# A change to a kernel

A Trainium2 kernel in Tile. Each change is traced through the code before it is run; then its result is given, and at the end why.

## The inputs

From the reference program:

~~~python
D_MODEL = 1024
BATCH = 1
SEQ = 256
DEPTH = 4
N_MIXERS = 3
HEAD_DIM = 64
ROT_DIM = HEAD_DIM // 4
ROPE_THETA = 500000.0
NORM_EPS = 1e-6
D_FF = 4 * D_MODEL
DIFF_HEADS = D_MODEL // (2 * HEAD_DIM)
DIFF_QK_WIDTH = DIFF_HEADS * 2 * HEAD_DIM
DIFF_V_DIM = 2 * HEAD_DIM
DIFF_IN = 2 * DIFF_QK_WIDTH + DIFF_HEADS * DIFF_V_DIM
DENSE_Q_BLOCK = 128
MOBA_HEADS = D_MODEL // HEAD_DIM
MOBA_BLOCK = 256
MOBA_TOPK = 3
MOBA_Q_CHUNK = 32
MOBA_IN = 3 * MOBA_HEADS * HEAD_DIM
SWA_HEADS = D_MODEL // HEAD_DIM
SWA_KV_HEADS = SWA_HEADS // 8
SWA_WINDOW = 128
SWA_Q_BLOCK = SWA_WINDOW
SWA_IN = (SWA_HEADS + 2 * SWA_KV_HEADS) * HEAD_DIM
N_DIFF = (DEPTH + 2) // 3
N_MOBA = (DEPTH + 1) // 3
N_SWA = DEPTH // 3
kernel_name = "hybrid_diff_moba_swa_sink_trunk"
_drawn_inputs = setup_inputs
def setup_inputs(seed: int = 0) -> dict:
    key = jax.random.key(seed)
    ks = jax.random.split(key, 24)
    f32 = jnp.float32
    nrm = lambda k, shape, scale: jax.random.normal(k, shape, f32) * scale
    x = jax.random.normal(ks[0], (BATCH, SEQ, D_MODEL), f32)
    positions = jnp.broadcast_to(jnp.arange(SEQ, dtype=jnp.int32)[None, :], (BATCH, SEQ))
    return {
        "x": x,
        "positions": positions,
        "attn_norm_g": 1.0 + nrm(ks[1], (DEPTH, D_MODEL), 0.02),
        "mlp_norm_g": 1.0 + nrm(ks[2], (DEPTH, D_MODEL), 0.02),
        "diff_w_in": nrm(ks[3], (N_DIFF, D_MODEL, DIFF_IN), D_MODEL ** -0.5),
        "diff_w_out": nrm(ks[4], (N_DIFF, DIFF_HEADS * DIFF_V_DIM, D_MODEL), (DIFF_HEADS * DIFF_V_DIM) ** -0.5),
        "diff_lam_q1": nrm(ks[5], (N_DIFF, HEAD_DIM), 0.1),
        "diff_lam_k1": nrm(ks[6], (N_DIFF, HEAD_DIM), 0.1),
        "diff_lam_q2": nrm(ks[7], (N_DIFF, HEAD_DIM), 0.1),
        "diff_lam_k2": nrm(ks[8], (N_DIFF, HEAD_DIM), 0.1),
        "diff_subln_g": 1.0 + nrm(ks[9], (N_DIFF, DIFF_V_DIM), 0.02),
        "moba_w_in": nrm(ks[10], (N_MOBA, D_MODEL, MOBA_IN), D_MODEL ** -0.5),
        "moba_w_out": nrm(ks[11], (N_MOBA, MOBA_HEADS * HEAD_DIM, D_MODEL), (MOBA_HEADS * HEAD_DIM) ** -0.5),
        "swa_w_in": nrm(ks[12], (N_SWA, D_MODEL, SWA_IN), D_MODEL ** -0.5),
        "swa_b_in": nrm(ks[13], (N_SWA, SWA_IN), 0.02),
        "swa_sinks": nrm(ks[14], (N_SWA, SWA_HEADS), 0.5),
        "swa_w_out": nrm(ks[15], (N_SWA, SWA_HEADS * HEAD_DIM, D_MODEL), (SWA_HEADS * HEAD_DIM) ** -0.5),
        "mlp_w_up": nrm(ks[16], (DEPTH, D_MODEL, D_FF), D_MODEL ** -0.5),
        "mlp_w_down": nrm(ks[17], (DEPTH, D_FF, D_MODEL), 0.5 * D_FF ** -0.5),
        "final_norm_g": 1.0 + nrm(ks[18], (D_MODEL,), 0.02),
    }
def setup_inputs(seed=0):
    import zlib
    import numpy as np
    out = dict(_drawn_inputs(seed))
    spreads = {}
    factors = {'mlp_norm_g': 3.19,
     'diff_subln_g': 3.591,
     'swa_b_in': 24.706,
     'swa_sinks': 20.581,
     'final_norm_g': 8.299}
    for name, (base, spread) in spreads.items():
        noise = np.random.default_rng([zlib.crc32(name.encode()), seed]).standard_normal(out[name].shape)
        drawn = base * np.exp(spread * noise) if base else spread * noise
        out[name] = __import__('jax').numpy.asarray(drawn.astype(out[name].dtype))
    for name, factor in factors.items():
        out[name] = (out[name] * factor).astype(out[name].dtype)
    return out
~~~

## The kernel

This version passes the check below.

~~~python
import math
from contextlib import ExitStack
import numpy as np
import concourse.bass as bass
import concourse.tile as tile
from concourse import mybir
from concourse._compat import with_exitstack
from concourse.masks import make_identity
F32 = mybir.dt.float32
F32R = mybir.dt.float32r
I32 = mybir.dt.int32
AF = mybir.ActivationFunctionType
OP = mybir.AluOpType
AX = mybir.AxisListType
P = 128
D = 1024
S = 256
NT = S // P
DEPTH = 4
FF = 4096
HD = 64
EPS = 1e-6
THETA = 500000.0
NEG = -1.0e38
LOOK = 3
def f(ap):
    return ap.bitcast(F32)
@with_exitstack
def trunk(ctx: ExitStack, tc: tile.TileContext, xT, positions, ang, mng, diff_w_in, diff_w_out,
          lq1, lk1, lq2, lk2, subg, moba_w_in, moba_w_out, swa_w_in, swa_b_in, swa_sinks,
          swa_w_out, w_up, w_down, fng, outT):
    nc = tc.nc
    V, A, G, T = nc.vector, nc.scalar, nc.gpsimd, nc.tensor
    cst = ctx.enter_context(tc.tile_pool(name="cst", bufs=1))
    sb = ctx.enter_context(tc.tile_pool(name="sb", bufs=2))
    ps = ctx.enter_context(tc.tile_pool(name="ps", bufs=4, space=bass.MemoryType.PSUM))
    def bank(tag, name):
        return ps.tile([P, 512], F32, tag=tag, name=name, bufs=4)
    todo, staged = [], []
    def piece(*loads):
        todo.append(loads)
    def stage():
        i = len(staged)
        raw = sb.tile([P, 2048], F32, tag="raw", name=f"raw{i}", bufs=3)
        for dst, src in todo[i]:
            nc.sync.dma_start(dst(raw), src)
        hi = sb.tile([P, 2048], F32R, tag="whi", name=f"whi{i}", bufs=4)
        lo = sb.tile([P, 2048], F32R, tag="wlo", name=f"wlo{i}", bufs=4)
        for h in range(2):
            s = slice(h * 1024, (h + 1) * 1024)
            A.activation(hi[:, s], raw[:, s], AF.Copy)
            V.tensor_tensor(lo[:, s], raw[:, s], f(hi[:, s]), op=OP.subtract)
        staged.append((hi, lo))
    used = [0]
    def take():
        i = used[0]
        used[0] += 1
        while len(staged) < min(len(todo), i + LOOK + 1):
            stage()
        return staged[i]
    def r3(n):
        return lambda t: t.rearrange("p (a b) -> p a b", a=n)
    def in_piece(w, kh, cols):
        wv = w.rearrange("(a p) c -> p a c", p=P)
        loads, at = [], 0
        for c0, n in cols:
            loads.append((
                lambda t, at=at, n=n: r3(4)(t)[:, :, at:at + n],
                wv[:, 4 * kh:4 * kh + 4, c0:c0 + n],
            ))
            at += n
        assert at == 512
        piece(*loads)
    def row_piece(w, g):
        piece((r3(2), w[256 * g:256 * g + 256, :].rearrange("(a p) c -> p a c", p=P)))
    def list_pieces():
        for i in range(DEPTH):
            mixer, slot = i % 3, i // 3
            if mixer == 2:
                wi = swa_w_in[slot]
                piece((r3(8), wi[:, 1024:1280].rearrange("(a p) c -> p a c", p=P)))
                for c in range(2):
                    for kh in range(2):
                        in_piece(wi, kh, [(256 * c, 256), (512 + 256 * c, 256)])
                wo = swa_w_out[slot].rearrange("(h b p) c -> h p b c", h=2, p=HD)
                for g in range(4):
                    piece(*[
                        (lambda t, h=h: r3(2)(t)[HD * h:HD * h + HD], wo[h, :, 2 * g:2 * g + 2, :])
                        for h in range(2)
                    ])
            else:
                wi = (diff_w_in if mixer == 0 else moba_w_in)[slot]
                for c in (0, "v", 1, 2, "v", 3):
                    for kh in range(2):
                        if c == "v":
                            v0 = 2048 + 512 * sum(1 for x in order_v if x == (i, 0))
                            in_piece(wi, kh, [(v0, 512)])
                        else:
                            in_piece(wi, kh, [(256 * c, 256), (1024 + 256 * c, 256)])
                    if c == "v":
                        order_v.append((i, 0))
                wo = (diff_w_out if mixer == 0 else moba_w_out)[slot]
                for g in range(4):
                    row_piece(wo, g)
            for g in range(16):
                piece((r3(8), w_up[i, :, 256 * g:256 * g + 256].rearrange("(a p) c -> p a c", p=P)))
                if g > 0:
                    row_piece(w_down[i], g - 1)
            row_piece(w_down[i], 15)
    order_v = []
    list_pieces()
    hT = [cst.tile([P, 512], F32, name=f"hT{j}") for j in range(4)]
    xv = xT.rearrange("(b p) t -> p b t", p=P)
    for j in range(4):
        nc.scalar.dma_start(r3(2)(hT[j]), xv[:, 2 * j:2 * j + 2, :])
    gn = cst.tile([P, 3 * DEPTH * 8], F32, name="gn")
    gv = gn[:, :].rearrange("p (k l b) -> p k l b", k=3, l=DEPTH)
    nc.scalar.dma_start(gv[:, 0], ang)
    nc.scalar.dma_start(gv[:, 1], mng)
    nc.scalar.dma_start(gv[:, 2, 0], fng)
    ident = cst.tile([P, P], F32, name="ident")
    make_identity(nc, ident)
    ones = cst.tile([P, 1], F32, name="ones")
    G.memset(ones, 1.0)
    causal = cst.tile([P, 3, P], F32, name="causal")
    band = cst.tile([P, 3, P], F32, name="band")
    for m in (causal, band):
        G.memset(m, 0.0)
        for j in (0, 2):
            G.affine_select(out=m[:, j, :], in_=m[:, j, :], compare_op=OP.is_ge, fill=NEG, base=0,
                            pattern=[[-1, P]], channel_multiplier=1)
    G.affine_select(out=band[:, 1, :], in_=band[:, 1, :], compare_op=OP.is_gt, fill=NEG, base=0,
                    pattern=[[1, P]], channel_multiplier=-1)
    def bcast(dram, n):
        return bass.AP(tensor=dram.tensor, offset=dram.offset, ap=[[0, P], [1, n]])
    posi = cst.tile([P, NT], I32, name="posi")
    nc.scalar.dma_start(posi, positions)
    posf = cst.tile([P, NT], F32, name="posf")
    V.tensor_copy(posf, posi)
    inv = np.float32(THETA) ** (-np.arange(0, 16, 2, dtype=np.float32) / np.float32(16))
    invt = cst.tile([P, NT, 8], F32, name="invt")
    for j in range(8):
        G.memset(invt[:, :, j:j + 1], float(inv[j]))
    an = cst.tile([P, NT, 8], F32, name="an")
    V.tensor_tensor(an, invt, posf[:, :, None].to_broadcast([P, NT, 8]), op=OP.mult)
    MAGIC = 12582912.0
    def nearest(src, period):
        q = cst.tile([P, NT, 8], F32, name="q")
        V.tensor_scalar(q, src, 1.0 / period, None, op0=OP.mult)
        V.tensor_scalar(q, q, MAGIC, None, op0=OP.add)
        V.tensor_scalar(q, q, -MAGIC, None, op0=OP.add)
        return q
    def cut(x, bits):
        m, e = math.frexp(x)
        return math.ldexp(math.floor(m * 2 ** bits), e - bits)
    big = 128.0 * math.pi
    n1 = nearest(an, big)
    rest = big
    for _ in range(3):
        c = cut(rest, 8)
        rest -= c
        V.scalar_tensor_tensor(an, n1, -c, an, op0=OP.mult, op1=OP.add)
    an_lo = cst.tile([P, NT, 8], F32, name="an_lo")
    V.tensor_scalar(an_lo, n1, -rest, None, op0=OP.mult)
    n2 = nearest(an, 2.0 * math.pi)
    rest = 2.0 * math.pi
    c = cut(rest, 16)
    rest -= c
    V.scalar_tensor_tensor(an, n2, -c, an, op0=OP.mult, op1=OP.add)
    V.scalar_tensor_tensor(an_lo, n2, -rest, an_lo, op0=OP.mult, op1=OP.add)
    V.tensor_tensor(an, an, an_lo, op=OP.add)
    PI = 3.1415925
    V.tensor_scalar(an, an, PI, -PI, op0=OP.min, op1=OP.max)
    cc = cst.tile([P, NT, 16], F32, name="cc")
    sn = cst.tile([P, NT, 8], F32, name="sn")
    nsn = cst.tile([P, NT, 8], F32, name="nsn")
    ab = cst.tile([P, NT, 8], F32, name="ab")
    V.scalar_tensor_tensor(ab, an, -1.0, an, op0=OP.mult, op1=OP.max)
    V.tensor_scalar(ab, ab, -1.0, math.pi / 2, op0=OP.mult, op1=OP.add)
    A.activation(sn, an, AF.Sin)
    A.activation(cc[:, :, 0:8], ab, AF.Sin)
    V.tensor_copy(cc[:, :, 8:16], cc[:, :, 0:8])
    V.tensor_scalar(nsn, sn, -1.0, None, op0=OP.mult)
    lam_init = [0.8 - 0.6 * math.exp(-0.3 * i) for i in (0, 3)]
    lv = cst.tile([P, 4, 2, HD], F32, name="lv")
    for j, t in enumerate((lq1, lk1, lq2, lk2)):
        nc.scalar.dma_start(lv[:, j], bass.AP(tensor=t.tensor, offset=t.offset, ap=[[0, P], [HD, 2], [1, HD]]))
    lp = cst.tile([P, 2, 2, HD], F32, name="lp")
    V.tensor_tensor(lp, lv[:, 0::2], lv[:, 1::2], op=OP.mult)
    ls = cst.tile([P, 2, 2], F32, name="ls")
    V.tensor_reduce(ls, lp, axis=AX.X, op=OP.add)
    A.activation(ls, ls, AF.Exp)
    nlam = cst.tile([P, 2], F32, name="nlam")
    V.tensor_tensor(nlam, ls[:, 1], ls[:, 0], op=OP.subtract)
    for s in range(2):
        V.tensor_scalar(nlam[:, s:s + 1], nlam[:, s:s + 1], -lam_init[s], None, op0=OP.add)
    sg = cst.tile([P, 2], F32, name="sg")
    nc.scalar.dma_start(sg, subg)
    for s in range(2):
        V.tensor_scalar(sg[:, s:s + 1], sg[:, s:s + 1], 1.0 - lam_init[s], None, op0=OP.mult)
    sink = cst.tile([P, 16], F32, name="sink")
    nc.scalar.dma_start(sink, bcast(swa_sinks, 16))
    nsink = cst.tile([P, 16], F32, name="nsink")
    V.tensor_scalar(nsink, sink, -1.0, None, op0=OP.mult)
    bias = cst.tile([P, 1280], F32, name="bias")
    nc.scalar.dma_start(bias, bcast(swa_b_in, 1280))
    def rsqrt(y, x, n):
        t = sb.tile([P, n], F32, tag=f"nw{n}", name="nw")
        V.tensor_scalar(y.bitcast(I32), x.bitcast(I32), -0.5, 1597463007.0, op0=OP.mult, op1=OP.add)
        for _ in range(3):
            V.tensor_tensor(t, y, y, op=OP.mult)
            V.scalar_tensor_tensor(t, t, -0.5, x, op0=OP.mult, op1=OP.mult)
            V.scalar_tensor_tensor(y, t, 1.5, y, op0=OP.add, op1=OP.mult)
    class Normed:
        pass
    def new_norm(gain):
        n = Normed()
        n.gain, n.hi, n.lo, n.acc = gain, [], [], None
        return n
    def norm_part(n, j):
        hi = sb.tile([P, 512], F32R, tag=f"hghi{j}", name=f"hghi{j}", bufs=1)
        lo = sb.tile([P, 512], F32R, tag=f"hglo{j}", name=f"hglo{j}", bufs=1)
        for b in range(2):
            s = slice(256 * b, 256 * b + 256)
            g = n.gain[:, 2 * j + b:2 * j + b + 1]
            A.activation(hi[:, s], hT[j][:, s], AF.Copy, scale=g)
            V.scalar_tensor_tensor(lo[:, s], hT[j][:, s], g, f(hi[:, s]), op0=OP.mult, op1=OP.subtract)
        n.hi.append(hi)
        n.lo.append(lo)
        norm_sum(n, j)
    def norm_sum(n, j):
        sq = sb.tile([P, 512], F32, tag="relu", name="sq")
        A.activation(sq, hT[j], AF.Square)
        if j == 0:
            n.acc = sq
        else:
            acc = sb.tile([P, 512], F32, tag="u", name="acc2")
            V.tensor_tensor(acc, n.acc, sq, op=OP.add)
            n.acc = acc
    def norm_factor(n):
        p = bank("wk", "p_sum")
        for t in range(NT):
            for b in range(2):
                T.matmul(p[:, t:t + 1], n.acc[:, 256 * b + P * t:256 * b + P * t + P], ones,
                         start=(b == 0), stop=(b == 1))
        x = sb.tile([P, NT], F32, tag="nx", name="nx")
        V.tensor_scalar(x, p[:, 0:NT], 1.0 / D, EPS, op0=OP.mult, op1=OP.add)
        r = sb.tile([P, NT], F32, tag="nr", name="nr")
        rsqrt(r, x, NT)
        return r
    def along(col):
        p = bank("wk", "p_row")
        for t in range(NT):
            T.matmul(p[:, P * t:P * t + P], col[:, t:t + 1].to_broadcast([P, P]), ident,
                     start=True, stop=True)
        row = sb.tile([P, S], F32, tag="row", name="row")
        V.tensor_copy(row, p[:, :S])
        return row
    def mm3(out, lh, ll, rh, rl, start, stop, **kw):
        T.matmul(out, lh, rh, start=start, stop=False, **kw)
        T.matmul(out, lh, rl, start=False, stop=False, **kw)
        T.matmul(out, ll, rh, start=False, stop=stop, **kw)
    def proj(n, widths):
        width, pieces = widths
        parts = [take() for _ in range(pieces)]
        kb = 8 // pieces
        out = []
        for t in range(NT):
            p = bank("acc", "p_in")
            for k in range(8):
                hi, lo = (r3(kb)(x)[:, k % kb, :] for x in parts[k // kb])
                s = slice(256 * (k % 2) + P * t, 256 * (k % 2) + P * t + P)
                ah, al = n.hi[k // 2][:, s], n.lo[k // 2][:, s]
                T.matmul(p[:, :width], ah, hi, start=(k == 0), stop=False)
                T.matmul(p[:, :width], ah, lo, start=False, stop=False)
                T.matmul(p[:, :width], al, hi, start=False, stop=(k == 7))
            out.append(p)
        return out
    def rope(x, nsub):
        ta = sb.tile([P, NT, nsub, 16], F32, tag="ropea", name="ropea")
        tb = sb.tile([P, NT, nsub, 16], F32, tag="ropeb", name="ropeb")
        V.tensor_tensor(ta, x[:, :, :, 0:16], cc[:, :, None, :].to_broadcast([P, NT, nsub, 16]), op=OP.mult)
        V.tensor_tensor(tb[:, :, :, 0:8], x[:, :, :, 8:16],
                        nsn[:, :, None, :].to_broadcast([P, NT, nsub, 8]), op=OP.mult)
        V.tensor_tensor(tb[:, :, :, 8:16], x[:, :, :, 0:8],
                        sn[:, :, None, :].to_broadcast([P, NT, nsub, 8]), op=OP.mult)
        V.tensor_tensor(x[:, :, :, 0:16], ta, tb, op=OP.add)
    def scores(q, k, mask, sinks):
        p = bank("wk", "p_s")
        T.matmul(p[:, 0:P], q(0), k(1), start=True, stop=True)
        T.matmul(p[:, P:3 * P], q(1), k(2), start=True, stop=True)
        ns = sb.tile([P, 3 * P], F32, tag="ns", name="ns", bufs=2)
        nm = sb.tile([P, NT], F32, tag="nm", name="nm", bufs=4)
        l = sb.tile([P, NT], F32, tag="l", name="l", bufs=4)
        e = sb.tile([P, 3 * P], F32, tag="e", name="e", bufs=4)
        mk = mask[:, :, :].rearrange("p a b -> p (a b)")
        for t in range(NT):
            s = slice(0, P) if t == 0 else slice(P, 3 * P)
            V.tensor_tensor_reduce(ns[:, s], p[:, s], mk[:, s], op0=OP.add, op1=OP.min, scale=-1.0,
                                   scalar=3.0e38 if sinks is None else sinks[1], accum_out=nm[:, t:t + 1])
            A.activation(e[:, s], ns[:, s], AF.Exp, bias=nm[:, t:t + 1], scale=-1.0, accum_out=l[:, t:t + 1])
        if sinks is not None:
            es = sb.tile([P, NT], F32, tag="es", name="es", bufs=2)
            A.activation(es, nm, AF.Exp, bias=sinks[0])
            V.tensor_tensor(l, l, es, op=OP.add)
        return e, l
    def transposed(e):
        p = bank("wk", "p_t")
        for j in range(3):
            T.transpose(p[:, P * j:P * j + P], e[:, P * j:P * j + P], ident)
        t = sb.tile([P, 3 * P], F32, tag="et", name="et", bufs=3)
        A.activation(t, p[:, :3 * P], AF.Copy)
        return t
    def times_v(o, et, v):
        T.matmul(o(0), et[:, 0:P], v(0), start=True, stop=True)
        T.matmul(o(1), et[:, P:2 * P], v(0), start=True, stop=False)
        T.matmul(o(1), et[:, 2 * P:3 * P], v(1), start=False, stop=True)
    pair = []
    def out_part(o, gain, b):
        p = bank("wk", "p_o")
        for t in range(NT):
            T.transpose(p[:, P * t:P * t + P], o[:, t, :], ident)
        if b % 2 == 0:
            pair[:] = [sb.tile([P, 512], F32R, tag=f"u{x}", name=f"o{x}", bufs=4) for x in "hl"]
        hi, lo = (x[:, S * (b % 2):S * (b % 2) + S] for x in pair)
        if gain is None:
            A.activation(hi, p[:, :S], AF.Copy)
            V.tensor_tensor(lo, p[:, :S], f(hi), op=OP.subtract)
        else:
            A.activation(hi, p[:, :S], AF.Copy, scale=gain)
            V.scalar_tensor_tensor(lo, p[:, :S], gain, f(hi), op0=OP.mult, op1=OP.subtract)
        return hi, lo
    def diff_block(slot, q, k, v, b):
        e, l = [], []
        for c in range(2):
            x, y = scores(lambda t, c=c: q(c, t), lambda n, c=c: k(c, n), causal, None)
            e.append(x)
            l.append(y)
        c2 = sb.tile([P, NT], F32, tag="c2", name="c2")
        V.reciprocal(c2, l[1])
        V.scalar_tensor_tensor(c2, c2, nlam[:, slot:slot + 1], l[0], op0=OP.mult, op1=OP.mult)
        for t in range(NT):
            s = slice(0, P) if t == 0 else slice(P, 3 * P)
            V.scalar_tensor_tensor(e[0][:, s], e[1][:, s], c2[:, t:t + 1], e[0][:, s], op0=OP.mult, op1=OP.add)
        et = transposed(e[0])
        p = bank("wk", "p_av")
        times_v(lambda t: p[:, P * t:P * t + P], et, v)
        ss = sb.tile([P, NT], F32, tag="ss", name="ss")
        junk = sb.tile([P, P], F32, tag="junk", name="junk")
        for t in range(NT):
            A.activation(junk, p[:, P * t:P * t + P], AF.Square, accum_out=ss[:, t:t + 1])
        rl = sb.tile([P, NT], F32, tag="rl", name="rl")
        V.reciprocal(rl, l[0])
        V.scalar_tensor_tensor(ss, ss, 1.0 / P, rl, op0=OP.mult, op1=OP.mult)
        V.tensor_tensor(ss, ss, rl, op=OP.mult)
        V.tensor_scalar(ss, ss, EPS, None, op0=OP.add)
        y = sb.tile([P, NT], F32, tag="ry", name="ry")
        rsqrt(y, ss, NT)
        V.tensor_tensor(y, y, rl, op=OP.mult)
        o = sb.tile([P, NT, P], F32, tag="o", name="o")
        for t in range(NT):
            A.activation(o[:, t, :], p[:, P * t:P * t + P], AF.Copy, scale=y[:, t:t + 1])
        return out_part(o, sg[:, slot:slot + 1], b)
    def head_block(q, k, v, mask, sinks, b):
        p = bank("wk", "p_av")
        pv = p[:, :2 * P].rearrange("p (t h e) -> p t h e", t=NT, h=2)
        rl = sb.tile([P, NT, 2], F32, tag="rl2", name="rl2")
        ets = []
        for c in range(2):
            e, l = scores(lambda t, c=c: q(c, t), lambda n, c=c: k(c, n), mask, None if sinks is None else sinks[c])
            V.reciprocal(rl[:, :, c], l)
            ets.append(transposed(e))
        for c in range(2):
            times_v(lambda t, c=c: pv[:, t, c, :], ets[c], lambda n, c=c: v(c, n))
        o = sb.tile([P, NT, P], F32, tag="o", name="o")
        V.tensor_tensor(o[:, :, :].rearrange("p t (h e) -> p t h e", h=2), pv,
                        rl[:, :, :, None].to_broadcast([P, NT, 2, HD]), op=OP.mult)
        return out_part(o, None, b)
    def turn(dst, src, t, blocks, scale):
        p = bank("wk", "p_qk")
        n = len(blocks)
        for j, blk in enumerate(blocks):
            T.transpose(p[:, P * j:P * j + P], blk, ident)
        for d, lo, hi, sc in dst:
            A.activation(d[:, :, P * t:P * t + P], p[:, P * lo:P * hi].rearrange("p (b m) -> p b m", m=P),
                         AF.Copy, scale=sc)
    def mixer_layer(i, n):
        mixer, slot = i % 3, i // 3
        r = norm_factor(n)
        parts = []
        if mixer == 2:
            p = proj(n, (256, 1))
            kv = sb.tile([P, NT, 256], F32, tag="kv", name="kv", bufs=1)
            for t in range(NT):
                V.scalar_tensor_tensor(kv[:, t, :], p[t][:, :256], r[:, t:t + 1], bias[:, 1024:1280],
                                       op0=OP.mult, op1=OP.add)
            rope(kv[:, :, 0:P].rearrange("p t (s e) -> p t s e", e=HD), 2)
            kT = sb.tile([P, 1, S], F32, tag="kTs", name="kTs", bufs=1)
            for t in range(NT):
                turn([(kT, 0, 1, 1.0)], None, t, [kv[:, t, 0:P]], None)
            for c in range(2):
                p = proj(n, (512, 2))
                qn = sb.tile([P, NT, 512], F32, tag="qn", name="qn")
                for t in range(NT):
                    for h in range(2):
                        s = slice(256 * h, 256 * h + 256)
                        o = qn[:, t, :].rearrange("p (b h e) -> p b h e", h=2, e=HD)[:, :, h, :]
                        bs = bias[:, 512 * h + 256 * c:512 * h + 256 * c + 256]
                        V.scalar_tensor_tensor(o, p[t][:, s].rearrange("p (b e) -> p b e", e=HD), r[:, t:t + 1],
                                               bs.rearrange("p (b e) -> p b e", e=HD), op0=OP.mult, op1=OP.add)
                rope(qn[:, :, :].rearrange("p t (s e) -> p t s e", e=HD), 8)
                qT = sb.tile([P, 4, S], F32, tag="qT", name="qTs")
                for t in range(NT):
                    turn([(qT, 0, 4, 0.125)], None, t, [qn[:, t, P * b:P * b + P] for b in range(4)], None)
                for b in range(4):
                    h = 4 * c + b
                    parts.append(head_block(
                        lambda s, t, b=b, qT=qT: qT[HD * s:HD * s + HD, b, P * t:P * t + P],
                        lambda s, m: kT[HD * s:HD * s + HD, 0, 0:P * m],
                        lambda s, m: kv[:, m, P + HD * s:P + HD * s + HD],
                        band,
                        [(sink[:, h + 8 * s:h + 8 * s + 1], nsink[:, h + 8 * s:h + 8 * s + 1]) for s in range(2)],
                        h,
                    ))
        else:
            v = sb.tile([P, NT, 1024], F32, tag="v", name="v", bufs=1)
            vdone = 0
            waiting = []
            for c in (0, "v", 1, 2, "v", 3):
                p = proj(n, (512, 2))
                if c == "v":
                    for t in range(NT):
                        A.activation(v[:, t, 512 * vdone:512 * vdone + 512], p[t], AF.Copy, scale=r[:, t:t + 1])
                    vdone += 1
                else:
                    qk = sb.tile([P, NT, 512], F32, tag="qn", name="qk")
                    for t in range(NT):
                        A.activation(qk[:, t, :], p[t], AF.Copy, scale=r[:, t:t + 1])
                    rope(qk[:, :, :].rearrange("p t (s e) -> p t s e", e=HD), 8)
                    qT = sb.tile([P, 2, S], F32, tag="qT", name="qT")
                    kT = sb.tile([P, 2, S], F32, tag="kT", name="kT")
                    for t in range(NT):
                        turn([(qT, 0, 2, 0.125), (kT, 2, 4, 1.0)], None, t,
                             [qk[:, t, P * b:P * b + P] for b in range(4)], None)
                    waiting.append((c, qT, kT))
                while waiting and waiting[0][0] < 2 * vdone:
                    c0, qT, kT = waiting.pop(0)
                    for b in range(2):
                        q = lambda s, t, b=b, qT=qT: qT[HD * s:HD * s + HD, b, P * t:P * t + P]
                        k = lambda s, m, b=b, kT=kT: kT[HD * s:HD * s + HD, b, 0:P * m]
                        h = 2 * c0 + b
                        if mixer == 0:
                            parts.append(diff_block(slot, q, k, lambda m, h=h: v[:, m, P * h:P * h + P], h))
                        else:
                            parts.append(head_block(
                                q, k, lambda s, m, h=h: v[:, m, P * h + HD * s:P * h + HD * s + HD], causal, None, h))
        return parts
    class Down:
        def __init__(self):
            self.banks = [bank("acc", f"p_d{j}") for j in range(4)]
        def add(self, ins, first, last):
            hi, lo = (r3(2)(x) for x in take())
            for j in range(4):
                for b in range(2):
                    d = 2 * j + b
                    for a in range(2):
                        ih, il = ins[a]
                        mm3(self.banks[j][:, 256 * b:256 * b + 256], hi[:, a, P * d:P * d + P],
                            lo[:, a, P * d:P * d + P], ih, il,
                            start=(first and a == 0 and b == 0), stop=(last and a == 1),
                            skip_group_check=True)
    def mlp(i, n):
        r = norm_factor(n)
        r2 = sb.tile([P, NT], F32, tag="r2", name="r2")
        V.tensor_tensor(r2, r, r, op=OP.mult)
        row = along(r2)
        down = Down()
        pend = None
        for g in range(16):
            hi, lo = (r3(8)(x) for x in take())
            p = bank("wk", "p_up")
            for b in range(2):
                for k in range(8):
                    s = slice(256 * (k % 2), 256 * (k % 2) + 256)
                    mm3(p[:, 256 * b:256 * b + 256], hi[:, k, P * b:P * b + P], lo[:, k, P * b:P * b + P],
                        n.hi[k // 2][:, s], n.lo[k // 2][:, s], start=(k == 0), stop=(k == 7))
            t = sb.tile([P, 512], F32, tag="relu", name="relu")
            A.activation(t, p, AF.Relu)
            u = sb.tile([P, 512], F32, tag="u", name="u")
            V.tensor_tensor(u, t, t, op=OP.mult)
            uh = sb.tile([P, 512], F32R, tag="uh", name="uh", bufs=4)
            ul = sb.tile([P, 512], F32R, tag="ul", name="ul", bufs=4)
            A.activation(uh, u, AF.Copy)
            V.tensor_tensor(ul, u, f(uh), op=OP.subtract)
            ins = [(uh[:, 256 * a:256 * a + 256], ul[:, 256 * a:256 * a + 256]) for a in range(2)]
            if g > 0:
                down.add(pend, g == 1, False)
            pend = ins
        down.add(pend, False, True)
        return down, row
    n = new_norm(gv[:, 0, 0, :])
    for j in range(4):
        norm_part(n, j)
    for i in range(DEPTH):
        parts = mixer_layer(i, n)
        out = Down()
        for g in range(4):
            out.add(parts[2 * g:2 * g + 2], g == 0, g == 3)
        n = new_norm(gv[:, 1, i, :])
        for j in range(4):
            V.tensor_tensor(hT[j], out.banks[j], hT[j], op=OP.add)
            norm_part(n, j)
        down, row = mlp(i, n)
        if i + 1 < DEPTH:
            n = new_norm(gv[:, 0, i + 1, :])
        else:
            n = new_norm(None)
        for j in range(4):
            t = sb.tile([P, 512], F32, tag="u", name="y")
            V.tensor_tensor(r3(2)(t), r3(2)(down.banks[j]), row[:, None, :].to_broadcast([P, 2, S]), op=OP.mult)
            V.tensor_tensor(hT[j], t, hT[j], op=OP.add)
            if i + 1 < DEPTH:
                norm_part(n, j)
            else:
                norm_sum(n, j)
    row = along(norm_factor(n))
    ov = outT.rearrange("(b p) t -> p b t", p=P)
    for j in range(4):
        t = sb.tile([P, 512], F32, tag="u", name="y")
        for b in range(2):
            s = slice(256 * b, 256 * b + 256)
            V.scalar_tensor_tensor(t[:, s], hT[j][:, s], gv[:, 2, 0, 2 * j + b:2 * j + b + 1], row,
                                   op0=OP.mult, op1=OP.mult)
        nc.sync.dma_start(ov[:, 2 * j:2 * j + 2, :], r3(2)(t))
def kernel(**inputs):
    import concourse.bacc as bacc
    from concourse.bass_utils import run_bass_kernel_spmd
    def arr(name):
        return np.asarray(inputs[name])
    def blocks(g):
        return np.ascontiguousarray(np.moveaxis(g.reshape(*g.shape[:-1], 8, P), -1, 0))
    given = {
        "xT": np.ascontiguousarray(arr("x")[0].T),
        "positions": np.ascontiguousarray(arr("positions")[0].reshape(NT, P).T),
        "ang": blocks(arr("attn_norm_g")),
        "mng": blocks(arr("mlp_norm_g")),
        "diff_w_in": arr("diff_w_in"),
        "diff_w_out": arr("diff_w_out"),
        "lq1": arr("diff_lam_q1"),
        "lk1": arr("diff_lam_k1"),
        "lq2": arr("diff_lam_q2"),
        "lk2": arr("diff_lam_k2"),
        "subg": np.ascontiguousarray(arr("diff_subln_g").T),
        "moba_w_in": arr("moba_w_in"),
        "moba_w_out": arr("moba_w_out"),
        "swa_w_in": arr("swa_w_in"),
        "swa_b_in": arr("swa_b_in"),
        "swa_sinks": arr("swa_sinks"),
        "swa_w_out": arr("swa_w_out"),
        "w_up": arr("mlp_w_up"),
        "w_down": arr("mlp_w_down"),
        "fng": blocks(arr("final_norm_g")),
    }
    nc = bacc.Bacc("TRN2", target_bir_lowering=False, num_devices=1)
    arrays, args = {}, []
    for name, a in given.items():
        a = np.ascontiguousarray(a)
        arrays[f"in_{name}"] = a
        args.append(nc.dram_tensor(f"in_{name}", a.shape, mybir.dt.from_np(a.dtype), kind="ExternalInput").ap())
    args.append(nc.dram_tensor("out_T", (D, S), F32, kind="ExternalOutput").ap())
    with tile.TileContext(nc) as tc:
        trunk(tc, *args)
    res = run_bass_kernel_spmd(nc, [arrays], core_ids=[0])
    return np.ascontiguousarray(res.results[0]["out_T"].T)[None]
~~~

## The check

Each version is built for the chip and then run in the instruction-level simulator with its race detector on. The run must end, and the outputs must be finite and agree with the reference within bounds. A version can fail by a data race, a semaphore race, a deadlock, NaN or inf, wrong values, a read of memory that it has not written, or a refusal by the build. The simulator fills memory that was never written with NaN and refuses most reads of bytes that still belong to an earlier tile. Tile gives a tile its slot at its first write; tiles of one tag take their slots in the order in which the code first writes them, while other ready work may be reordered; a deadlock over slots is found when the kernel is built. The race detector takes semaphore waits and drains, with what follows from them, as order. Queue order serves between TensorE's matmuls and transposes, except in the row-tile case below; on another engine it does not order a compute instruction's write after an earlier compute instruction's read, whatever the distance. It also counts as data races, when nothing orders them, two engines on one PSUM bank and 32-partition quadrant, reads included; two matmuls from different row tiles of one tiling mode into one bank and quadrant; and two Pool instructions in which different Q7 cores both read or both write the same 16 partitions, the cores being counted from each operand's start partition. A wait on an engine's compute instruction covers its earlier compute instructions. Most reads of SBUF or PSUM bytes last written under another tensor's name are refused, padding included.

## Change 1, to the kernel above

~~~diff
--- before.py
+++ after.py
@@ -90,7 +90,7 @@
                     ])
             else:
                 wi = (diff_w_in if mixer == 0 else moba_w_in)[slot]
-                for c in (0, "v", 1, 2, "v", 3):
+                for c in ("v", 0, 1, "v", 2, 3):
                     for kh in range(2):
                         if c == "v":
                             v0 = 2048 + 512 * sum(1 for x in order_v if x == (i, 0))
@@ -120,7 +120,7 @@
     nc.scalar.dma_start(gv[:, 2, 0], fng)
     ident = cst.tile([P, P], F32, name="ident")
     make_identity(nc, ident)
-    ones = cst.tile([P, 1], F32, name="ones")
+    ones = cst.tile([P, P], F32, name="ones")
     G.memset(ones, 1.0)
     causal = cst.tile([P, 3, P], F32, name="causal")
     band = cst.tile([P, 3, P], F32, name="band")
@@ -182,10 +182,10 @@
     V.tensor_copy(cc[:, :, 8:16], cc[:, :, 0:8])
     V.tensor_scalar(nsn, sn, -1.0, None, op0=OP.mult)
     lam_init = [0.8 - 0.6 * math.exp(-0.3 * i) for i in (0, 3)]
-    lv = cst.tile([P, 4, 2, HD], F32, name="lv")
+    lv = sb.tile([P, 4, 2, HD], F32, tag="o", name="lv")
     for j, t in enumerate((lq1, lk1, lq2, lk2)):
         nc.scalar.dma_start(lv[:, j], bass.AP(tensor=t.tensor, offset=t.offset, ap=[[0, P], [HD, 2], [1, HD]]))
-    lp = cst.tile([P, 2, 2, HD], F32, name="lp")
+    lp = sb.tile([P, 2, 2, HD], F32, tag="ropea", name="lp")
     V.tensor_tensor(lp, lv[:, 0::2], lv[:, 1::2], op=OP.mult)
     ls = cst.tile([P, 2, 2], F32, name="ls")
     V.tensor_reduce(ls, lp, axis=AX.X, op=OP.add)
@@ -202,10 +202,8 @@
     nc.scalar.dma_start(sink, bcast(swa_sinks, 16))
     nsink = cst.tile([P, 16], F32, name="nsink")
     V.tensor_scalar(nsink, sink, -1.0, None, op0=OP.mult)
-    bias = cst.tile([P, 1280], F32, name="bias")
-    nc.scalar.dma_start(bias, bcast(swa_b_in, 1280))
     def rsqrt(y, x, n):
-        t = sb.tile([P, n], F32, tag=f"nw{n}", name="nw")
+        t = sb.tile([P, n], F32, tag=f"nw{n}", name="nw", bufs=2 if n == NT else 1)
         V.tensor_scalar(y.bitcast(I32), x.bitcast(I32), -0.5, 1597463007.0, op0=OP.mult, op1=OP.add)
         for _ in range(3):
             V.tensor_tensor(t, y, y, op=OP.mult)
@@ -227,7 +225,6 @@
             V.scalar_tensor_tensor(lo[:, s], hT[j][:, s], g, f(hi[:, s]), op0=OP.mult, op1=OP.subtract)
         n.hi.append(hi)
         n.lo.append(lo)
-        norm_sum(n, j)
     def norm_sum(n, j):
         sq = sb.tile([P, 512], F32, tag="relu", name="sq")
         A.activation(sq, hT[j], AF.Square)
@@ -237,25 +234,25 @@
             acc = sb.tile([P, 512], F32, tag="u", name="acc2")
             V.tensor_tensor(acc, n.acc, sq, op=OP.add)
             n.acc = acc
+        if j == 3:
+            acc = sb.tile([P, S], F32, tag="acc3", name="acc3", bufs=1)
+            V.tensor_tensor(acc, n.acc[:, :S], n.acc[:, S:], op=OP.add)
+            n.acc = acc
     def norm_factor(n):
         p = bank("wk", "p_sum")
         for t in range(NT):
-            for b in range(2):
-                T.matmul(p[:, t:t + 1], n.acc[:, 256 * b + P * t:256 * b + P * t + P], ones,
-                         start=(b == 0), stop=(b == 1))
+            T.matmul(p[:, P * t:P * t + P], n.acc[:, P * t:P * t + P], ones, start=True, stop=True)
         x = sb.tile([P, NT], F32, tag="nx", name="nx")
-        V.tensor_scalar(x, p[:, 0:NT], 1.0 / D, EPS, op0=OP.mult, op1=OP.add)
+        V.tensor_scalar(x, p[:, :S].rearrange("p (t m) -> p t m", m=P)[:, :, 0], 1.0 / D, EPS, op0=OP.mult, op1=OP.add)
         r = sb.tile([P, NT], F32, tag="nr", name="nr")
         rsqrt(r, x, NT)
         return r
-    def along(col):
+    def mean_row(n):
         p = bank("wk", "p_row")
-        for t in range(NT):
-            T.matmul(p[:, P * t:P * t + P], col[:, t:t + 1].to_broadcast([P, P]), ident,
-                     start=True, stop=True)
-        row = sb.tile([P, S], F32, tag="row", name="row")
-        V.tensor_copy(row, p[:, :S])
-        return row
+        T.matmul(p[:, :S], ones, n.acc, start=True, stop=True)
+        x = sb.tile([P, S], F32, tag="rowx", name="rowx", bufs=1)
+        V.tensor_scalar(x, p[:, :S], 1.0 / D, EPS, op0=OP.mult, op1=OP.add)
+        return x
     def mm3(out, lh, ll, rh, rl, start, stop, **kw):
         T.matmul(out, lh, rh, start=start, stop=False, **kw)
         T.matmul(out, lh, rl, start=False, stop=False, **kw)
@@ -286,24 +283,32 @@
                         sn[:, :, None, :].to_broadcast([P, NT, nsub, 8]), op=OP.mult)
         V.tensor_tensor(x[:, :, :, 0:16], ta, tb, op=OP.add)
     def scores(q, k, mask, sinks):
-        p = bank("wk", "p_s")
-        T.matmul(p[:, 0:P], q(0), k(1), start=True, stop=True)
-        T.matmul(p[:, P:3 * P], q(1), k(2), start=True, stop=True)
-        ns = sb.tile([P, 3 * P], F32, tag="ns", name="ns", bufs=2)
-        nm = sb.tile([P, NT], F32, tag="nm", name="nm", bufs=4)
-        l = sb.tile([P, NT], F32, tag="l", name="l", bufs=4)
-        e = sb.tile([P, 3 * P], F32, tag="e", name="e", bufs=4)
-        mk = mask[:, :, :].rearrange("p a b -> p (a b)")
-        for t in range(NT):
-            s = slice(0, P) if t == 0 else slice(P, 3 * P)
-            V.tensor_tensor_reduce(ns[:, s], p[:, s], mk[:, s], op0=OP.add, op1=OP.min, scale=-1.0,
-                                   scalar=3.0e38 if sinks is None else sinks[1], accum_out=nm[:, t:t + 1])
-            A.activation(e[:, s], ns[:, s], AF.Exp, bias=nm[:, t:t + 1], scale=-1.0, accum_out=l[:, t:t + 1])
-        if sinks is not None:
-            es = sb.tile([P, NT], F32, tag="es", name="es", bufs=2)
-            A.activation(es, nm, AF.Exp, bias=sinks[0])
-            V.tensor_tensor(l, l, es, op=OP.add)
-        return e, l
+        p0, p1 = bank("wk", "p_s0"), bank("wk", "p_s1")
+        (qh, ql), (kh, kl) = q, k
+        for p, t, n in ((p0, 0, P), (p1, 1, S)):
+            o = p[:, :2 * n].rearrange("p (h m) -> p h m", h=2)
+            a = slice(P * t, P * t + P)
+            mm3(o, qh[:, a], ql[:, a], kh[:, :, :n], kl[:, :, :n], True, True)
+        out = []
+        for c in range(2):
+            ns = sb.tile([P, 3 * P], F32, tag="ns", name="ns", bufs=2)
+            nm = sb.tile([P, NT], F32, tag="nm", name="nm", bufs=4)
+            l = sb.tile([P, NT], F32, tag="l", name="l", bufs=6)
+            e = sb.tile([P, 3 * P], F32, tag="e", name="e", bufs=4)
+            mk = mask[:, :, :].rearrange("p a b -> p (a b)")
+            for t, p, n in ((0, p0, P), (1, p1, S)):
+                s = slice(0, P) if t == 0 else slice(P, 3 * P)
+                V.tensor_tensor_reduce(ns[:, s], p[:, n * c:n * c + n], mk[:, s], op0=OP.add, op1=OP.min,
+                                       scale=-1.0, scalar=3.0e38 if sinks is None else sinks[c][1],
+                                       accum_out=nm[:, t:t + 1])
+                A.activation(e[:, s], ns[:, s], AF.Exp, bias=nm[:, t:t + 1], scale=-1.0,
+                             accum_out=l[:, t:t + 1])
+            if sinks is not None:
+                es = sb.tile([P, NT], F32, tag="es", name="es", bufs=2)
+                A.activation(es, nm, AF.Exp, bias=sinks[c][0])
+                V.tensor_tensor(l, l, es, op=OP.add)
+            out.append((e, l))
+        return out
     def transposed(e):
         p = bank("wk", "p_t")
         for j in range(3):
@@ -315,6 +320,11 @@
         T.matmul(o(0), et[:, 0:P], v(0), start=True, stop=True)
         T.matmul(o(1), et[:, P:2 * P], v(0), start=True, stop=False)
         T.matmul(o(1), et[:, 2 * P:3 * P], v(1), start=False, stop=True)
+    kpad = [[cst.tile([P, 2, 2, S], F32R, name=f"kpad{x}{j}") for x in "hl"] for j in range(2)]
+    for j in range(2):
+        for x in range(2):
+            for h in range(2):
+                G.memset(f(kpad[j][x][HD * (1 - h):HD * (1 - h) + HD, :, h, :]), 0.0)
     pair = []
     def out_part(o, gain, b):
         p = bank("wk", "p_o")
@@ -330,25 +340,25 @@
             A.activation(hi, p[:, :S], AF.Copy, scale=gain)
             V.scalar_tensor_tensor(lo, p[:, :S], gain, f(hi), op0=OP.mult, op1=OP.subtract)
         return hi, lo
-    def diff_block(slot, q, k, v, b):
-        e, l = [], []
-        for c in range(2):
-            x, y = scores(lambda t, c=c: q(c, t), lambda n, c=c: k(c, n), causal, None)
-            e.append(x)
-            l.append(y)
+    def diff_block(parts, slot, q, k, v, b):
+        e, l = zip(*scores(q, k, causal, None))
         c2 = sb.tile([P, NT], F32, tag="c2", name="c2")
         V.reciprocal(c2, l[1])
         V.scalar_tensor_tensor(c2, c2, nlam[:, slot:slot + 1], l[0], op0=OP.mult, op1=OP.mult)
         for t in range(NT):
             s = slice(0, P) if t == 0 else slice(P, 3 * P)
             V.scalar_tensor_tensor(e[0][:, s], e[1][:, s], c2[:, t:t + 1], e[0][:, s], op0=OP.mult, op1=OP.add)
+        yield
         et = transposed(e[0])
+        yield
         p = bank("wk", "p_av")
         times_v(lambda t: p[:, P * t:P * t + P], et, v)
         ss = sb.tile([P, NT], F32, tag="ss", name="ss")
+        o = sb.tile([P, NT, P], F32, tag="o", name="o")
+        A.activation(o, p[:, :S].rearrange("p (t m) -> p t m", m=P), AF.Copy)
         junk = sb.tile([P, P], F32, tag="junk", name="junk")
         for t in range(NT):
-            A.activation(junk, p[:, P * t:P * t + P], AF.Square, accum_out=ss[:, t:t + 1])
+            A.activation(junk, o[:, t], AF.Square, accum_out=ss[:, t:t + 1])
         rl = sb.tile([P, NT], F32, tag="rl", name="rl")
         V.reciprocal(rl, l[0])
         V.scalar_tensor_tensor(ss, ss, 1.0 / P, rl, op0=OP.mult, op1=OP.mult)
@@ -357,47 +367,64 @@
         y = sb.tile([P, NT], F32, tag="ry", name="ry")
         rsqrt(y, ss, NT)
         V.tensor_tensor(y, y, rl, op=OP.mult)
+        for t in range(NT):
+            V.tensor_scalar(o[:, t], o[:, t], y[:, t:t + 1], None, op0=OP.mult)
+        yield
+        parts.append(out_part(o, sg[:, slot:slot + 1], b))
+    def head_block(parts, q, k, v, mask, sinks, b):
+        rl = sb.tile([P, NT, 2], F32, tag="rl2", name="rl2")
+        es, ls = zip(*scores(q, k, mask, sinks))
+        for c in range(2):
+            V.reciprocal(rl[:, :, c], ls[c])
+        yield
+        ets = [transposed(e) for e in es]
+        yield
+        p = bank("wk", "p_av")
+        for c in range(2):
+            times_v(lambda t, c=c: p[:, S * t + P * c:S * t + P * c + P], ets[c], v)
         o = sb.tile([P, NT, P], F32, tag="o", name="o")
-        for t in range(NT):
-            A.activation(o[:, t, :], p[:, P * t:P * t + P], AF.Copy, scale=y[:, t:t + 1])
-        return out_part(o, sg[:, slot:slot + 1], b)
-    def head_block(q, k, v, mask, sinks, b):
-        p = bank("wk", "p_av")
-        pv = p[:, :2 * P].rearrange("p (t h e) -> p t h e", t=NT, h=2)
-        rl = sb.tile([P, NT, 2], F32, tag="rl2", name="rl2")
-        ets = []
+        pv = p[:, :].rearrange("p (t x) -> p t x", t=NT)
         for c in range(2):
-            e, l = scores(lambda t, c=c: q(c, t), lambda n, c=c: k(c, n), mask, None if sinks is None else sinks[c])
-            V.reciprocal(rl[:, :, c], l)
-            ets.append(transposed(e))
-        for c in range(2):
-            times_v(lambda t, c=c: pv[:, t, c, :], ets[c], lambda n, c=c: v(c, n))
-        o = sb.tile([P, NT, P], F32, tag="o", name="o")
-        V.tensor_tensor(o[:, :, :].rearrange("p t (h e) -> p t h e", h=2), pv,
-                        rl[:, :, :, None].to_broadcast([P, NT, 2, HD]), op=OP.mult)
-        return out_part(o, None, b)
-    def turn(dst, src, t, blocks, scale):
+            s = slice(HD * c, HD * c + HD)
+            V.tensor_tensor(o[:, :, s], pv[:, :, (P + HD) * c:(P + HD) * c + HD],
+                            rl[:, :, c:c + 1].to_broadcast([P, NT, HD]), op=OP.mult)
+        yield
+        parts.append(out_part(o, None, b))
+    line = []
+    def step(block=None):
+        line[:] = [x for x in line + ([block] if block is not None else []) if next(x, 0) is None]
+    def turn(src, n):
         p = bank("wk", "p_qk")
-        n = len(blocks)
-        for j, blk in enumerate(blocks):
-            T.transpose(p[:, P * j:P * j + P], blk, ident)
-        for d, lo, hi, sc in dst:
-            A.activation(d[:, :, P * t:P * t + P], p[:, P * lo:P * hi].rearrange("p (b m) -> p b m", m=P),
-                         AF.Copy, scale=sc)
+        for b in range(n):
+            for t in range(NT):
+                at = S * b + P * t
+                T.transpose(p[:, at:at + P], src(b, t), ident)
+        return p[:, :S * n].rearrange("p (b m) -> p b m", m=S)
+    def put_q(p):
+        q = [sb.tile([P, 2, S], F32R, tag=f"q{x}", name=f"q{x}") for x in "hl"]
+        A.activation(q[0], p, AF.Copy, scale=0.125)
+        V.scalar_tensor_tensor(q[1], p, 0.125, f(q[0]), op0=OP.mult, op1=OP.subtract)
+        return q
+    def put_k(k, p, n):
+        for h in range(2):
+            s = slice(HD * h, HD * h + HD)
+            A.activation(k[0][s, :n, h, :], p[s], AF.Copy)
+            V.tensor_tensor(k[1][s, :n, h, :], p[s], f(k[0][s, :n, h, :]), op=OP.subtract)
     def mixer_layer(i, n):
         mixer, slot = i % 3, i // 3
         r = norm_factor(n)
         parts = []
         if mixer == 2:
+            bias = sb.tile([P, 2048], F32, tag="v", name="bias", bufs=1)
+            nc.scalar.dma_start(bias[:, :1280], bcast(swa_b_in, 1280))
             p = proj(n, (256, 1))
-            kv = sb.tile([P, NT, 256], F32, tag="kv", name="kv", bufs=1)
+            kv = bias[:, 1280:1792].rearrange("p (t c) -> p t c", t=NT)
             for t in range(NT):
                 V.scalar_tensor_tensor(kv[:, t, :], p[t][:, :256], r[:, t:t + 1], bias[:, 1024:1280],
                                        op0=OP.mult, op1=OP.add)
             rope(kv[:, :, 0:P].rearrange("p t (s e) -> p t s e", e=HD), 2)
-            kT = sb.tile([P, 1, S], F32, tag="kTs", name="kTs", bufs=1)
-            for t in range(NT):
-                turn([(kT, 0, 1, 1.0)], None, t, [kv[:, t, 0:P]], None)
+            put_k(kpad[0], turn(lambda b, t: kv[:, t, 0:P], 1), 1)
+            kT = [x[:, 0] for x in kpad[0]]
             for c in range(2):
                 p = proj(n, (512, 2))
                 qn = sb.tile([P, NT, 512], F32, tag="qn", name="qn")
@@ -409,16 +436,12 @@
                         V.scalar_tensor_tensor(o, p[t][:, s].rearrange("p (b e) -> p b e", e=HD), r[:, t:t + 1],
                                                bs.rearrange("p (b e) -> p b e", e=HD), op0=OP.mult, op1=OP.add)
                 rope(qn[:, :, :].rearrange("p t (s e) -> p t s e", e=HD), 8)
-                qT = sb.tile([P, 4, S], F32, tag="qT", name="qTs")
-                for t in range(NT):
-                    turn([(qT, 0, 4, 0.125)], None, t, [qn[:, t, P * b:P * b + P] for b in range(4)], None)
                 for b in range(4):
+                    if b % 2 == 0:
+                        qT = put_q(turn(lambda j, t, b=b: qn[:, t, P * (b + j):P * (b + j) + P], 2))
                     h = 4 * c + b
-                    parts.append(head_block(
-                        lambda s, t, b=b, qT=qT: qT[HD * s:HD * s + HD, b, P * t:P * t + P],
-                        lambda s, m: kT[HD * s:HD * s + HD, 0, 0:P * m],
-                        lambda s, m: kv[:, m, P + HD * s:P + HD * s + HD],
-                        band,
+                    step(head_block(
+                        parts, [x[:, b % 2] for x in qT], kT, lambda m: kv[:, m, P:2 * P], band,
                         [(sink[:, h + 8 * s:h + 8 * s + 1], nsink[:, h + 8 * s:h + 8 * s + 1]) for s in range(2)],
                         h,
                     ))
@@ -426,7 +449,7 @@
             v = sb.tile([P, NT, 1024], F32, tag="v", name="v", bufs=1)
             vdone = 0
             waiting = []
-            for c in (0, "v", 1, 2, "v", 3):
+            for c in ("v", 0, 1, "v", 2, 3):
                 p = proj(n, (512, 2))
                 if c == "v":
                     for t in range(NT):
@@ -437,23 +460,22 @@
                     for t in range(NT):
                         A.activation(qk[:, t, :], p[t], AF.Copy, scale=r[:, t:t + 1])
                     rope(qk[:, :, :].rearrange("p t (s e) -> p t s e", e=HD), 8)
-                    qT = sb.tile([P, 2, S], F32, tag="qT", name="qT")
-                    kT = sb.tile([P, 2, S], F32, tag="kT", name="kT")
-                    for t in range(NT):
-                        turn([(qT, 0, 2, 0.125), (kT, 2, 4, 1.0)], None, t,
-                             [qk[:, t, P * b:P * b + P] for b in range(4)], None)
+                    qT = put_q(turn(lambda j, t: qk[:, t, P * j:P * j + P], 2))
+                    kT = kpad[c % 2]
+                    put_k(kT, turn(lambda j, t: qk[:, t, P * (2 + j):P * (2 + j) + P], 2), 2)
                     waiting.append((c, qT, kT))
                 while waiting and waiting[0][0] < 2 * vdone:
                     c0, qT, kT = waiting.pop(0)
                     for b in range(2):
-                        q = lambda s, t, b=b, qT=qT: qT[HD * s:HD * s + HD, b, P * t:P * t + P]
-                        k = lambda s, m, b=b, kT=kT: kT[HD * s:HD * s + HD, b, 0:P * m]
+                        q, k = [x[:, b] for x in qT], [x[:, b] for x in kT]
                         h = 2 * c0 + b
+                        vh = lambda m, h=h: v[:, m, P * h:P * h + P]
                         if mixer == 0:
-                            parts.append(diff_block(slot, q, k, lambda m, h=h: v[:, m, P * h:P * h + P], h))
+                            step(diff_block(parts, slot, q, k, vh, h))
                         else:
-                            parts.append(head_block(
-                                q, k, lambda s, m, h=h: v[:, m, P * h + HD * s:P * h + HD * s + HD], causal, None, h))
+                            step(head_block(parts, q, k, vh, causal, None, h))
+        while line:
+            step()
         return parts
     class Down:
         def __init__(self):
@@ -470,10 +492,6 @@
                             start=(first and a == 0 and b == 0), stop=(last and a == 1),
                             skip_group_check=True)
     def mlp(i, n):
-        r = norm_factor(n)
-        r2 = sb.tile([P, NT], F32, tag="r2", name="r2")
-        V.tensor_tensor(r2, r, r, op=OP.mult)
-        row = along(r2)
         down = Down()
         pend = None
         for g in range(16):
@@ -496,11 +514,17 @@
             if g > 0:
                 down.add(pend, g == 1, False)
             pend = ins
+            if g == 1:
+                x = mean_row(n)
+                row = sb.tile([P, S], F32, tag="row", name="row", bufs=1)
+                V.reciprocal(row, x)
         down.add(pend, False, True)
         return down, row
     n = new_norm(gv[:, 0, 0, :])
     for j in range(4):
         norm_part(n, j)
+    for j in range(4):
+        norm_sum(n, j)
     for i in range(DEPTH):
         parts = mixer_layer(i, n)
         out = Down()
@@ -510,6 +534,8 @@
         for j in range(4):
             V.tensor_tensor(hT[j], out.banks[j], hT[j], op=OP.add)
             norm_part(n, j)
+        for j in range(4):
+            norm_sum(n, j)
         down, row = mlp(i, n)
         if i + 1 < DEPTH:
             n = new_norm(gv[:, 0, i + 1, :])
@@ -521,9 +547,11 @@
             V.tensor_tensor(hT[j], t, hT[j], op=OP.add)
             if i + 1 < DEPTH:
                 norm_part(n, j)
-            else:
-                norm_sum(n, j)
-    row = along(norm_factor(n))
+        for j in range(4):
+            norm_sum(n, j)
+    x = mean_row(n)
+    row = sb.tile([P, S], F32, tag="row", name="row", bufs=1)
+    rsqrt(row, x, S)
     ov = outT.rearrange("(b p) t -> p b t", p=P)
     for j in range(4):
         t = sb.tile([P, 512], F32, tag="u", name="y")
~~~

### Trace

**Step 1. Inventory, in diff order.**
- `list_pieces`: mixer piece order becomes `("v", 0, 1, "v", 2, 3)`.
- `ones` grows from [P,1] to [P,P].
- `lv` moves to tag "o", `lp` to tag "ropea".
- The constant `bias` goes; the `rsqrt` scratch gets `bufs=1` for n=256.
- `norm_sum` leaves `norm_part` and ends in a tile "acc3".
- `norm_factor` multiplies by wide ones; `along` becomes `mean_row` (tag "rowx").
- `scores` takes two "wk" banks and F32R hi/lo operands; `l` gets 6 slots.
- Four `kpad` constants [P,2,2,S] arrive, with Pool memsets.
- `diff_block` and `head_block` become generators driven by `step`.
- `turn` is rewritten, `put_q`, `put_k` are new; tags "qh", "ql" replace "qT", and `kpad` replaces "kT", "kTs".
- SWA `bias` and `kv` move into one tile of tag "v".
- `mlp` calls `mean_row` at g == 1; the tail uses `rsqrt(row, x, S)`.

**Step 2. Piece order.** Does the load order still match the `take` order? Both loops read `("v", 0, 1, "v", 2, 3)`, two pieces each. `order_v` gives v0 = 2048, then 2560. With `vdone` = 1 after the first v, c = 0 and 1 satisfy `waiting[0][0] < 2 * vdone` at once, and they read v columns 0 to 511. After the second v, c = 2 and 3 read 512 to 1023. The orders agree.

**Step 3. Norms.** For `norm_factor`, `n.acc[:, P*t:P*t+P]` is [128,128] and `ones` [128,128], so each token's sum stands in 128 equal columns; `[:, :, 0]` picks columns 0 and 128, shape [P,2]. For `mean_row`, `ones` as stationary and `n.acc` [128,256] moving puts every token's sum on all partitions. `V.reciprocal(row, x)` is r squared, as needed for the squared ReLU. The acc3 halves add d-blocks b=0 and b=1 of the same token. In `norm_sum`, "relu" and "u" hold two slots each: sq0 and sq1 feed acc2, which frees both before sq3. The acc3 slot is read by the mixer's `norm_factor` or at g == 1, earlier in code than its next write. Nothing stalls.

**Step 4. Scores.** q is [P,S] after `x[:, b]`; k is [P,2,S]. For t=0 the output is [P,2,128], for t=1 [P,2,256] = 512 columns, one bank. Head h of `kpad` is filled only on partitions 64h to 64h+63 by `put_k`; the other half is zeroed by `HD * (1 - h)`. Does an unwritten byte reach the PE? h=0 zeroes 64:128, h=1 zeroes 0:64, both block indices; `put_k(..., 2)` fills the rest. SWA reads only `x[:, 0]` and writes `:1`. No unwritten byte is read.

Are Pool's partial memsets in conflict? The two halves name different bytes, and no other Pool write touches `kpad`, so no race follows.

The zeros are written through `f(...)`, as F32, into bytes that an F32R matmul reads. Zero is unchanged by any rounding; whether the builder asks for an F32R writer, the Trainium skill does not say.

**Step 5. The pipeline.** Each block has three yields, four segments. A steady `step` runs A's `out_part`, B's `times_v`, C's `transposed`, D's `scores`, oldest first. Blocks end in start order, so `parts` is in h order and `pair` alternates properly. "et" (3): B's two are read before C's two are written. "rl2" (2): B's is read before D's is written, C's is the other. "o" (2): A's is read before B's is written. "e" (4) and "l" (6) hold at most C's and D's pairs. `wk` (4): every bank's reader is in the same segment as its write. No slot cycle appears.

`kpad[c % 2]`: the scores of c run in the first `next`, before `put_k` of c+2. Tile orders the write after those matmuls.

**Step 6. Values.** `times_v` puts head c at columns 256t + 128c, both heads' V wide; the wanted columns are 0:64 for c=0 and 192:256 for c=1, which is `(P + HD) * c`. In each "wk" bank the groups open and close one after another, so `first_mm` clearing bits over the bank (the Trainium skill's PSUM page) hurts no open sum. `put_q`: hi = 0.125p rounded, lo = 0.125p − hi. In `diff_block`, `o` is copied first, squared from SBUF, then scaled by `y` in place: same algebra. ACT and VectorE reads of one bank in `put_k` are kept apart by Tile's bank tracking.

**Step 7. The "v" slot.** bias fills 0:1280, kv 1280:1792 of a [P,2048] tile, 8192 bytes, equal to `v`. kv is written before rope reads it; the tail is not read. Sound.

**Step 8. Space.** Many tags moved, so the total is added in bytes per partition.
- raw 24576, whi 32768, wlo 32768: 90112.
- hghi and hglo, 8 × 2048: 106496.
- relu 4096, u 4096, uh and ul 16384: 131072.
- v 8192, qn 8192, qh and ql 8192: 155648.
- ropea and ropeb 4096: 159744.
- ns 3072, e 6144, et 4608: 173568.
- o: the slot takes the larger of 1024 and `lv`'s 2048, twice: 177664.
- junk 1024; row, rowx, nw256, acc3 at 1024 each: 182784.
- hT 8192, gn 384, ident 512, ones 512, causal and band 3072: 195456.
- kpad 4 × 4096: 211840.

The limit is 224 − 16 = 208 KiB, 212992, by the Trainium skill's SBUF page. 1152 bytes remain for the small tiles.

**Step 9. The small tiles.** Tile pads SBUF tiles to 32 bytes per partition. Constants: posi, posf, ls, nlam, sg at 32 = 160; seven of 64 (invt, an, q, an_lo, sn, nsn, ab) = 448; cc 128; sink and nsink 128: 864. Working tags: nx, nr, nw2, c2, ss, rl, ry at two slots = 448; rl2 64; es 64; nm 128; l 192: 896. The sum is 1760, and the total 213600, which is 608 over.

Is the sum sound against the passing version? Undoing the changes (minus kpad 16384, qh/ql 8192, o growth 2048, three 1024 tiles, ones growth; plus row 1024, qT 8192, kT 4096, kTs 1024, kv 2048, bias 5120, lv and lp 3072) gives about 208000, under 212992, consistent. Without any padding the small tiles need 992 and the total is 212832, which would fit by 160. Padding only each whole tag still needs 1248, giving 213088, over by 96.

**Step 10. Weighing.** The dataflow, slot order and arithmetic close. The remaining fault is the space total, 608 bytes past 208 KiB under the stated padding; the F32 zeros in `kpad` are a lesser doubt of the same kind. The forecast is that the build refuses the kernel for lack of SBUF, with doubt left by the exact padding and limit.

Verdict before the run: the build refuses it (chance of passing: 42 in 100).

### Result

The version was refused by the build.

~~~text
ValueError: Not enough space for pool "sb" with 179.375 kb per partition, max_allocated=0 in MemoryType.SB. There was 178.625 kb per partition left
  Pool allocated at kernel.py:35
  line 600, in kernel: trunk(tc, *args)
~~~

## Trying a fix

Steps 8 to 10 found it: pool "sb" wants 179.375 kb and has 178.625 kb, so 768 bytes must go. The tail's 1024-byte "nw256" can borrow idle "ropea". Separately, `kpad` memsets at partition 64 use Pool cores other than full-height memsets do; whole-tile memsets align them.

~~~diff
--- before.py
+++ after.py
@@ -204,5 +204,5 @@
     V.tensor_scalar(nsink, sink, -1.0, None, op0=OP.mult)
     def rsqrt(y, x, n):
-        t = sb.tile([P, n], F32, tag=f"nw{n}", name="nw", bufs=2 if n == NT else 1)
+        t = sb.tile([P, n], F32, tag=f"nw{n}" if n == NT else "ropea", name="nw")
         V.tensor_scalar(y.bitcast(I32), x.bitcast(I32), -0.5, 1597463007.0, op0=OP.mult, op1=OP.add)
         for _ in range(3):
@@ -324,6 +324,5 @@
     for j in range(2):
         for x in range(2):
-            for h in range(2):
-                G.memset(f(kpad[j][x][HD * (1 - h):HD * (1 - h) + HD, :, h, :]), 0.0)
+            G.memset(f(kpad[j][x][:, :, :, :]), 0.0)
     pair = []
     def out_part(o, gain, b):
~~~

The tail scratch fits a 1024-byte "ropea" slot, whose users are finished by then. "sb" falls to 178.375 kb, 256 bytes below what is left. Whole-tile memsets keep the zeros, and `put_k` waits for them before filling its half. The main doubt is whether F32R matmuls accept zeros written as F32; slot order or a race hidden behind the space error is a smaller one. Passing is more likely than not. Chance of passing: 71 in 100.

The patched version passed the check.

The build accepts the pools and the check passes, so the space fault is cured; the patched version was not run on a chip. Moving the scratch saves 1024 bytes; tag "acc3", free once the tail's `mean_row` has read it, would save as much. The memset hunk was not tested alone, so its cause is unproven. It gives up some freedom: each `put_k` write must follow a memset of its own bytes too.

## Why change 1 failed

A pool reserves for each tag its slots times its largest padded tile for as long as the pool is open, here the whole kernel, whenever the tiles are used. That is how Tile allocates, and it decides the case: a scratch used once, in the tail, costs as much as one used in every layer.

Before the change no 256-wide `nw`, no "acc3", no "rowx" and no `kpad` existed. The printed tiles of the two pools came to 208000 bytes, which left 4832 of the 212832 that the failing build had for them.

On a chip. The build refuses this version, so no program exists and nothing reaches a chip.

The trace in hindsight. The forecast was right, by the real cause. Steps 8 and 9 decided it; their "sb" part, 182784 plus 896, equals the message's demand exactly.

Step 9 is false in "which is 608 over": the message gives 768. The missing 160 lie outside "sb": the printed "cst" tiles come to 29920, while 208 KiB less 182912 is 30080. The printed lines do not explain them; step 8 took the page's approximate 208 KiB as exact. Its "1152 bytes remain", step 9's margins of 160 and 96 and step 10's 608 are off by the same 160.

The result settles the padding doubt. The second doubt, F32 zeros in `kpad`, is no fault in the check: the patched version still writes them through `f(...)`. Step 4's reason for finding no Pool race is not enough, since the check counts Q7 cores on 16 partitions and not bytes: a `kpad` memset that starts at partition 64 has cores 0 to 3 write partitions 64 to 127, which cores 4 to 7 write in full-height memsets such as that of `causal`. The runs do not show a race there: the first version was refused before it could run, and the patched version no longer has those memsets.

To carry over. When a change adds constant tiles and new tags to a nearly full SBUF, add each pool in bytes, slots times the largest padded tile of the tag, including tiles moved into an existing tag. Where the usable size is given only approximately, treat a margin of a few hundred bytes as unproved.
